# A change to a kernel

A Trainium2 kernel in raw Bass for eight cores. Each change is traced through the code before it is run; then its result is given, and at the end why.

## The inputs

From the reference program:

~~~python
D_MODEL = 2048
BATCH = 4
SEQ = 2048
DEPTH = 1
CHUNK = 64
HG_HEADS = 8
HG_DK = 128
HG_DV = 128
HG_WIDTH = HG_HEADS * HG_DV
AT_HEADS = 16
AT_DH = 64
AT_WIDTH = AT_HEADS * AT_DH
LEFT_CHUNKS = 8
BAND = (LEFT_CHUNKS + 1) * CHUNK
REL_CLIP = 256
N_REL = 2 * REL_CLIP + 1
D_FF = 4 * D_MODEL
N_BRANCH = 2
EPS = 1e-6
D_IN = 4 * HG_WIDTH + 3 * AT_WIDTH + N_BRANCH * D_MODEL
SPLIT_POINTS = (HG_WIDTH, 2 * HG_WIDTH, 3 * HG_WIDTH, 4 * HG_WIDTH,
                4 * HG_WIDTH + AT_WIDTH, 4 * HG_WIDTH + 2 * AT_WIDTH, 4 * HG_WIDTH + 3 * AT_WIDTH)
def setup_inputs(seed: int = 0) -> dict:
    key = jax.random.key(seed)
    ks = jax.random.split(key, 13)
    f32 = jnp.float32
    x = jax.random.normal(ks[0], (BATCH, SEQ, D_MODEL), f32)
    w_in = jax.random.normal(ks[1], (DEPTH, D_MODEL, D_IN), f32) * D_MODEL ** -0.5
    lb_logits = jax.random.normal(ks[2], (DEPTH + 1, HG_WIDTH), f32)
    hg_norm_w = 1.0 + 0.02 * jax.random.normal(ks[3], (DEPTH, HG_DV), f32)
    rel_bias = 0.1 * jax.random.normal(ks[4], (DEPTH, AT_HEADS, N_REL), f32)
    w_branch_a = jax.random.normal(ks[5], (DEPTH, HG_WIDTH, D_MODEL), f32) * HG_WIDTH ** -0.5
    w_branch_b = jax.random.normal(ks[6], (DEPTH, AT_WIDTH, D_MODEL), f32) * AT_WIDTH ** -0.5
    w_out = jax.random.normal(ks[7], (DEPTH, D_MODEL, D_MODEL), f32) * D_MODEL ** -0.5
    norm_mix_w = 1.0 + 0.02 * jax.random.normal(ks[8], (DEPTH, D_MODEL), f32)
    norm_mlp_w = 1.0 + 0.02 * jax.random.normal(ks[9], (DEPTH, D_MODEL), f32)
    w_up = jax.random.normal(ks[10], (DEPTH, D_MODEL, D_FF), f32) * D_MODEL ** -0.5
    w_down = jax.random.normal(ks[11], (DEPTH, D_FF, D_MODEL), f32) * D_FF ** -0.5
    norm_final_w = 1.0 + 0.02 * jax.random.normal(ks[12], (D_MODEL,), f32)
    return {"x": x, "w_in": w_in, "lb_logits": lb_logits, "hg_norm_w": hg_norm_w,
            "rel_bias": rel_bias, "w_branch_a": w_branch_a, "w_branch_b": w_branch_b,
            "w_out": w_out, "norm_mix_w": norm_mix_w, "norm_mlp_w": norm_mlp_w,
            "w_up": w_up, "w_down": w_down, "norm_final_w": norm_final_w}
~~~

## The kernel

This version passes the check below. Parts that the changes do not touch are left out, as marked.

~~~python
from contextlib import ExitStack
import numpy as np
import concourse.bass as bass
import concourse.mybir as mybir
from concourse.bass_utils import run_bass_kernel_spmd
F32 = mybir.dt.float32
BF16 = mybir.dt.bfloat16
AF = mybir.ActivationFunctionType
ALU = mybir.AluOpType
NEG = -30000.0
EPS = 1e-6
QS = 128.0 ** -0.5
SC = 64.0 ** -0.5
SB_LO = 16512
SB_HI = 229344
class Lay:
    def __init__(self, nc):
        self.nc = nc
        self.off = SB_LO
    def room(self, nbytes):
        at = (self.off + 63) // 64 * 64
        self.off = at + nbytes
        assert self.off <= SB_HI, self.off
        return at
    def put(self, name, shape, dtype, at=None):
        n = int(np.prod(shape))
        size = n * (2 if dtype == BF16 else 4)
        if at is None:
            at = self.room(size)
        assert at + size <= SB_HI, (name, at, size)
        t = self.nc.alloc_sbuf_tensor_at(name, [128, n], dtype, offset=at)
        ap = t[:, :]
        if len(shape) == 2:
            ap = ap.rearrange("p (a b) -> p a b", b=shape[1])
        elif len(shape) == 3:
            ap = ap.rearrange("p (a b c) -> p a b c", b=shape[1], c=shape[2])
        return ap
def build_nc():
    nc = bass.Bass("TRN2", target_bir_lowering=False)
    def din(name, shape):
        return nc.dram_tensor(name, shape, F32, kind="ExternalInput").ap()
# ... lines 42 to 55 left out
    rbt_d = din("rbt", [128, 16, 384])
    crep_d = din("crep", [128, 16])
    hb_d = din("hbias", [128, 1])
    out_d = nc.dram_tensor("out", [1024, 2048], F32, kind="ExternalOutput").ap()
    L = Lay(nc)
# ... lines 61 to 69 left out
    lb = L.put("lb", [8], F32)
    oml = L.put("oml", [8], F32)
# ... lines 72 to 77 stand in the diff
    H_off = L.room(32768)
    uT_h0 = L.put("uT_h0", [16, 512], BF16, at=H_off)
    uT_h1 = L.put("uT_h1", [16, 512], BF16, at=H_off + 16384)
    uT_own = L.put("uT_own", [16, 1024], BF16)
    top = L.off
    V_hg = L.put("V_hg", [16, 1024], BF16, at=top)
    L.off = top + 32768
# ... lines 85 to 91 left out
    L.off = top
    hres = L.put("hres", [8, 2048], F32)
    yaT = L.put("yaT", [8, 1024], BF16, at=top + 49152)
    top3 = L.off
    ybT = L.put("ybT", [8, 1024], BF16)
    top2 = L.off
    L.off = top + 32768
# ... lines 99 to 103 left out
    L.off = top3
# ... lines 105 to 109 left out
    Sb = [L.put("Sb_%s" % c, [8, 128], BF16, at=P_off + 2048 * i) for i, c in enumerate("ab")]
    eb_off = L.off
    f_eb = [L.put("f_eb_%s" % c, [512], F32) for c in "abc"]
    h_th = [L.put("h_th_%s" % c, [512], F32, at=(eb_off + 63) // 64 * 64 + 2048 * i) for i, c in enumerate("ab")]
    tok_off = L.off
    b_tok = [L.put("b_tok_%s" % c, [4, 128], BF16) for c in "ab"]
    b_As = [L.put("b_As_%s" % c, [512], BF16) for c in "ab"]
    h_kh = [L.put("h_kh_%s" % c, [512], BF16, at=tok_off + 1024 * i) for i, c in enumerate("ab")]
    h_kt = [L.put("h_kt_%s" % c, [4, 128], BF16, at=tok_off + 2048 + 1024 * i) for i, c in enumerate("ab")]
    b_os = L.put("b_os", [512], BF16)
    S0 = L.put("S0", [8, 128], F32)
    L.off = H_off
    T_s = [L.put("T_s_%s" % c, [8, 128], F32) for c in "ab"]
    f_om = [L.put("f_om_%s" % c, [512], F32) for c in "ab"]
    f_os = L.put("f_os", [512], F32)
    f_en = L.put("f_en", [512], F32)
    assert L.off <= H_off + 16384
    L.off = top
# ... lines 128 to 141 stand in the diff
    Vext.append(L.put("Vext_b", [12, 4, 65], BF16))
    PT.append(L.put("PT_b", [2, 640], BF16))
    assert L.off <= H_off + 16384
    assert L.off <= top + 49152
    L.off = top2
# ... lines 147 to 152 stand in the diff
    hn = [L.put("hn_%s" % c, [2048], BF16) for c in "ab"]
    junk5 = L.put("junk5", [2048], BF16)
# ... lines 155 to 161 left out
    slots.append(L.put("wslot_d", [16, 512], BF16, at=H_off))
    hid = [L.put("hid_%s" % c, [4, 1024], BF16, at=H_off + 16384 + 8192 * i) for i, c in enumerate("ab")]
    wrep = L.put("wrep", [2048], F32, at=top3)
    ost = [L.put("ost_%s" % c, [2048], F32, at=H_off + 32768 + 8192 * i) for i, c in enumerate("abcd")]
    U_F, U_HG, U_AT, U_GT, U_OUT, U_MLP, NU = 2, 4, 12, 18, 34, 39, 71
    def slot_of(u):
        if u < 38:
            return u % 3
# ... lines 170 to 181 stand in the diff
        held[slot_of(u)] += 16
        w_count.append(held[slot_of(u)])
    def t_before(n):
        return 15 * (n // 2) + 8 * (n % 2)
    with ExitStack() as es:
        ps = es.enter_context(nc.psum_tensor("ps", [128, 4096], F32))
        bk = [ps[:, 512 * i:512 * (i + 1)] for i in range(8)]
        def sem(name):
            return es.enter_context(nc.semaphore(name))
        w_in_s = [sem("w_landed_%s" % c) for c in "abcd"]
        c_dma, c_pool, c_dve, c_act = sem("c_dma"), sem("c_pool"), sem("c_dve"), sem("c_act")
        x_in = [sem("x_in_%s" % c) for c in "abcd"]
        wmix_in = sem("wmix_in")
        n_ssq, n_sd, n_rstd, n_xn, n_tp, n_ea, n_ed = [sem("n_" + c) for c in ("ssq", "sd", "rstd", "xn", "tp", "ea", "ed")]
        v_p, v_a, v_d = sem("v_p"), sem("v_a"), sem("v_d")
        hp_f, hp_tr, hp_s = sem("hp_f"), sem("hp_tr"), sem("hp_s")
        ha_th, ha_kt = sem("ha_th"), sem("ha_kt")
        hd_g, hd_P, hd_k, hd_s, hd_one = sem("hd_g"), sem("hd_P"), sem("hd_k"), sem("hd_s"), sem("hd_one")
        (p_q, p_f, p_g, p_tr, p_u, p_A, p_o, p_ms) = [sem("p_" + c) for c in ("q", "f", "g", "tr", "u", "A", "o", "ms")]
        (a_th, a_sq, a_sg, a_lg, a_eb, a_en, a_tok, a_os, a_ln, a_rs) = [
# ... lines 202 to 208 stand in the diff
        g_p, ga_g, gd_a, gd_b, gd_m = sem("g_p"), sem("ga_g"), sem("gd_a"), sem("gd_b"), sem("gd_m")
        h_in = [sem("h_in_%d" % t) for t in range(8)]
        wmlp_in = sem("wmlp_in")
        o_p, o_d = sem("o_p"), sem("o_d")
        m_ssq, m_sd, m_rstd, m_hn, m_tp, m_ea, m_ed = [sem("m_" + c) for c in ("ssq", "sd", "rstd", "hn", "tp", "ea", "ed")]
        u_p, u_r, u_h, y_p, y_d = sem("u_p"), sem("u_r"), sem("u_h"), sem("y_p"), sem("y_d")
        f_w, f_sq2, f_sd2, f_rs2, f_o = sem("f_w"), sem("f_sq2"), sem("f_sd2"), sem("f_rs2"), sem("f_o")
        out_s = [sem("out_%s" % c) for c in "abcd"]
# ... lines 217 to 222 left out
        def seg_of(u, s):
            f = slots[slot_of(u)].rearrange("p k c -> p (k c)")
            return [f[:, s * 2048 + k * 128:s * 2048 + (k + 1) * 128] for k in range(16)]
        def chain(e, out, lhs, rhs, done):
            for i in range(len(lhs)):
                ins = e.matmul(out, lhsT=lhs[i], rhs=rhs[i], start=i == 0, stop=i == len(lhs) - 1)
            ins.then_inc(done, 1)
        def sync_program(e):
# ... lines 231 to 234 left out
            for dst, src in ((lbl, lbl_d), (hgw, hgw_d), (crep, crep_d), (hb, hb_d)):
                e.dma_start(out=dst, in_=src).then_inc(c_dma, 16)
            for i in range(1, 16):
# ... lines 238 to 249 stand in the diff
                e.dma_start(out=hres[:, t, :], in_=xw[1024 + t * 128:1152 + t * 128, :]).then_inc(h_in[t], 16)
            e.dma_start(out=wmlp, in_=wmlp_d).then_inc(wmlp_in, 16)
# ... lines 252 to 258 left out
        def weight_loads(e, u):
            sl, done = slots[slot_of(u)], w_in_s[slot_of(u)]
            if u < U_AT:
                w, i, n = (w_v, u, 8192) if u < U_F else (w_f, u - U_F, 8192) if u < U_HG else (w_hg, u - U_HG, 6144)
                e.dma_start(out=sl.rearrange("p k c -> p (k c)")[:, 0:n], in_=w[i, :, :]).then_inc(done, 16)
            elif u < U_GT:
                e.dma_start(out=sl.rearrange("p k c -> p (k c)"), in_=w_at[u - U_AT, :, :]).then_inc(done, 16)
            elif u < U_OUT:
                e.dma_start(out=sl.rearrange("p k c -> p (k c)")[:, 0:6144], in_=w_gate[u - U_GT, :, :]).then_inc(done, 16)
            elif u < U_MLP:
# ... lines 269 to 272 left out
        def wait_unit_used(e, u):
            if u < U_F:
                e.wait_ge(v_p, 31 + u)
            elif u < U_HG:
                e.wait_ge(hp_f, 8 * (u - U_F + 1))
# ... lines 278 to 286 stand in the diff
                e.wait_ge(u_p, 8 * ((u - U_MLP) // 2 + 1))
            else:
                e.wait_ge(y_p, 8 * ((u - U_MLP) // 2 + 1))
        def pool_program(e):
# ... lines 291 to 321 left out
            for n in range(16):
# ... lines 323 to 328 left out
                else:
                    e.wait_ge(d_T, t_before(n))
                    e.tensor_tensor(out=Sb[par][:, 0, :], in0=T_s[1 - par][:, 7, :],
                                    in1=f_eb[(n - 1) % 3][:, 511:512].broadcast_to([128, 128]), op=ALU.mult).then_inc(l_sb, 1)
                ebc = f_eb[n % 3].rearrange("p (c t) -> p c t", t=64)
                e.wait_ge(a_eb, n + 1)
                for c0, c1 in ((0, 4), (4, 7)):
                    e.wait_ge(d_T, t_before(n) + c1)
                    e.tensor_tensor(out=Sb[par][:, c0 + 1:c1 + 1, :], in0=T_s[par][:, c0:c1, :],
                                    in1=ebc[:, c0:c1, 63:64].broadcast_to([128, c1 - c0, 128]), op=ALU.mult).then_inc(l_sb, 1)
# ... lines 339 to 343 left out
                if n == 11:
                    e.memset(Vext[0][:, :, :, 64:65], 1.0).then_inc(tp_i, 1)
            pool_ya(e, 15)
            e.wait_ge(l_ya, 16)
            e.memset(Vext[1][:, :, :, 64:65], 1.0).then_inc(tp_i, 1)
# ... lines 349 to 355 stand in the diff
            for u in range(21, 38):
                wait_unit_used(e, u - 3)
# ... lines 358 to 364 left out
        def pool_ya(e, n):
            e.wait_ge(d_om, n + 1)
            e.wait_ge(a_sg, n + 1)
            e.tensor_tensor(out=yaT[:, n // 2, (n % 2) * 512:(n % 2) * 512 + 512], in0=f_om[n % 2], in1=f_sg[n % 3],
                            op=ALU.mult).then_inc(l_ya, 1)
        def pe_transpose(e, i):
            e.wait_ge(n_xn, i + 1)
            for half, drained in ((0, n_ea), (1, n_ed)):
# ... lines 373 to 375 left out
                for f in range(8):
                    g = 8 * half + f
                    ins = e.transpose(out=bt[:, f * 128:(f + 1) * 128], in_=xn[i % 2][:, g * 128:(g + 1) * 128], identity=ident_b)
                ins.then_inc(n_tp, 1)
        def tile_cols(i):
            uT, t0 = ublk(i // 4)
            return uT, slice(t0 + (i % 4) * 128, t0 + (i % 4) * 128 + 128)
        def pe_values(e, i):
            uT, ts = tile_cols(i)
# ... lines 385 to 398 left out
        def pe_hist_tr(e, m):
# ... lines 400 to 405 left out
            for j in range(4):
                ins = e.transpose(out=bt[:, j * 128:(j + 1) * 128], in_=h_kh[m % 2][:, j * 128:(j + 1) * 128], identity=ident_b)
            ins.then_inc(hp_tr, 1)
        def pe_hist_s(e, m):
# ... lines 410 to 413 left out
            for j in range(4):
                ins = e.matmul(bk[4 + h % 2][:, 0:128], lhsT=h_kt[m % 2][:, j, :], rhs=V_hg[:, 4 * b + j, h * 128:(h + 1) * 128],
# ... lines 416 to 434 left out
        def own_proj(e, n, s, b, done, part=(0, 16)):
# ... lines 436 to 449 left out
        def pe_q(e, n, part=(0, 16)):
# ... lines 451 to 462 left out
        def pe_tr_A(e, n):
# ... lines 464 to 474 left out
            for j in range(4):
                ins = e.transpose(out=bt[:, j * 128:(j + 1) * 128], in_=kT[:, j * 128:(j + 1) * 128], identity=ident_b)
            ins.then_inc(p_tr, 1)
            for j in range(4):
                cs = slice(j * 128, (j + 1) * 128)
                ins = e.matmul(bk[4][:, cs], lhsT=kT[:, cs], rhs=qT[:, cs], start=True, stop=True)
            ins.then_inc(p_A, 1)
        def pe_u(e, n):
# ... lines 483 to 486 left out
            for c in range(8 - b):
                j, rows = c // 2, slice(c % 2 * 64, c % 2 * 64 + 64)
                ins = e.matmul(bk[5 + c % 2][:, j * 128:(j + 1) * 128], lhsT=b_tok[n % 2][rows, j, :],
                               rhs=V_hg[rows, 8 + 4 * b + j, h * 128:(h + 1) * 128], start=True, stop=True)
            ins.then_inc(p_u, 1)
        def pe_o(e, n):
# ... lines 493 to 497 left out
            for j in range(4):
                e.matmul(bk[7][:, j * 128:(j + 1) * 128], lhsT=V_hg[:, 8 + 4 * b + j, h * 128:(h + 1) * 128],
                         rhs=b_As[n % 2][:, j * 128:(j + 1) * 128], start=True, stop=False)
                for c in (2 * j, 2 * j + 1):
                    ins = e.matmul(bk[7][:, c * 64:(c + 1) * 64], lhsT=Sb[n % 2][:, c, :], rhs=b_qT[n % 2][:, c * 64:(c + 1) * 64],
# ... lines 503 to 509 left out
        def pe_own(e):
# ... lines 511 to 521 left out
            for n in range(16):
                pe_tr_A(e, n)
# ... lines 524 to 603 stand in the diff
                    rows = slice(hh * 64, hh * 64 + 64)
                    out = bk[hh][:, o * 128:(o + 1) * 128] if o < 3 else bk[2 + hh][:, (o - 3) * 128:(o - 2) * 128]
                    ins = e.matmul(out, lhsT=akT[j % 2][rows, kt * 128:(kt + 1) * 128], rhs=aqT[j % 2][rows, qt * 128:(qt + 1) * 128],
                                   start=True, stop=True)
            ins.then_inc(t_s, 1)
        def pe_weighted(e, P):
            j, qt = P // 8, P % 8
# ... lines 611 to 620 stand in the diff
                                   rhs=Vext[j // 2 % 2][:, qt + 4 - o, 2 * (j % 2) + hh, :], start=o == 0, stop=o == 4)
            ins.then_inc(t_o, 1)
# ... lines 623 to 625 left out
        def pe_attn(e):
            for P in range(64):
                j, qt = P // 8, P % 8
# ... lines 629 to 663 stand in the diff
                return i % 4, U_OUT + i // 4
            return 4 + i % 4, (37, 36, 35, 38)[i // 4 - 4]
        def pe_out_group(e, i):
            t, u = out_group(i)
            sl = slots[slot_of(u)]
            if i % 4 == 0:
                e.wait_ge(w_in_s[slot_of(u)], w_count[u])
            if i >= 6:
                e.wait_ge(o_d, i - 5)
            chain(e, bk[i % 6], [mergedT[:, k, t * 128:(t + 1) * 128] for k in range(16)], [sl[:, k, :] for k in range(16)], o_p)
        def pe_hn(e, t):
# ... lines 675 to 677 left out
            for f in range(8):
                ins = e.transpose(out=bk[6].bitcast(BF16)[:, f * 128:(f + 1) * 128], in_=hn[t % 2][:, f * 128:(f + 1) * 128], identity=ident_b)
            ins.then_inc(m_tp, 1)
            if t:
                e.wait_ge(m_ed, t)
            for f in range(8):
                ins = e.transpose(out=bk[7].bitcast(BF16)[:, f * 128:(f + 1) * 128], in_=hn[t % 2][:, (8 + f) * 128:(9 + f) * 128], identity=ident_b)
# ... lines 685 to 691 left out
        def pe_up(e, fb, un):
            half, fi, i = un // 4, un % 4, 8 * fb + un
# ... lines 694 to 706 left out
        def pe_mlp(e):
# ... lines 708 to 711 left out
            for fb in range(16):
# ... lines 713 to 715 left out
                for t in range(8):
# ... lines 717 to 724 left out
                    for k in range(4):
                        for cg in range(4):
                            ins = e.matmul(bk[4 + cg], lhsT=hid[fb % 2][:, k, t * 128:(t + 1) * 128], rhs=sb[:, k, cg * 512:(cg + 1) * 512],
# ... lines 728 to 817 left out
        def act_ms(e, n):
            e.wait_ge(p_ms, n + 1)
            if n:
                e.wait_ge(d_om, n)
            e.activation(out=f_os, in_=bk[4], func=AF.Ln, bias=eps_c[:, 0:1]).then_inc(a_ln, 1)
            e.wait_ge(a_ln, n + 1)
            e.activation(out=f_os, in_=f_os, func=AF.Exp, scale=-0.5).then_inc(a_rs, 1)
        def act_own(e):
# ... lines 826 to 831 left out
            act_exps(e, 0)
            for n in range(16):
# ... lines 834 to 867 stand in the diff
            hist = [qt + 4 - o < 4 for o in range(5)]
            e.wait_ge(t_s, P + 1)
# ... lines 870 to 872 left out
            for o0, o1 in ((3, 5),) if hist[3] == hist[4] else ((3, 4), (4, 5)):
                bias = hb[:, 0:1] if hist[o0] else 0.0
                ins = e.activation(out=PT[P % 2][:, :, o0 * 128:o1 * 128], in_=far[:, :, (o0 - 3) * 128:(o1 - 3) * 128], func=AF.Exp,
                                   bias=bias, scale=SC)
            ins.then_inc(ta_f, 1)
            e.wait_ge(td_s, P + 1)
            first = hist.index(True) if True in hist[0:3] else 3
            for o0, o1 in ((0, first), (first, 3)):
                if o0 < o1:
# ... lines 882 to 905 stand in the diff
        def act_hn_out(e, t):
            e.wait_ge(m_tp, 2 * t + 1)
# ... lines 908 to 914 left out
        def scalar_program(e):
            e.wait_ge(c_dve, 1)
            e.activation(out=lbw[:, 8:16], in_=lbw[:, 0:8], func=AF.Exp, scale=-1.0).then_inc(c_act, 1)
# ... lines 918 to 945 left out
        def dve_norm(e):
# ... lines 947 to 960 left out
            for i in range(16):
                uT, ts = tile_cols(i)
# ... lines 963 to 1014 left out
        def dve_As(e, n):
# ... lines 1016 to 1018 left out
            e.tensor_tensor(out=b_As[n % 2], in0=bk[4], in1=maskA, op=ALU.mult).then_inc(d_As, 1)
        def dve_T(e, n):
            h, b, par = n // 2, n % 2, n % 2
            e.wait_ge(p_u, n + 1)
# ... lines 1023 to 1025 left out
            for c in range(8 - b):
                ub = bk[5 + c % 2][:, (c // 2) * 128:(c // 2 + 1) * 128]
                if c == 0 and b == 0:
                    e.wait_ge(hd_s, h + 1)
                    e.tensor_tensor(out=T_s[par][:, 0, :], in0=S0[:, h, :], in1=ub, op=ALU.subtract).then_inc(d_T, 1)
# ... lines 1031 to 1033 left out
                e.wait_ge(d_T, t_before(n) + c)
                e.scalar_tensor_tensor(out=T_s[par][:, c, :], in0=prev, scalar=eb, in1=ub, op0=ALU.mult, op1=ALU.subtract).then_inc(d_T, 1)
        def dve_om(e, n):
# ... lines 1037 to 1043 stand in the diff
            dve_scan(e, 0)
            dve_hist_s(e, 7)
            dve_kq(e, 0)
            for n in range(16):
                if n + 1 < 16:
                    dve_g(e, n + 1)
                dve_As(e, n)
# ... lines 1051 to 1080 stand in the diff
                e.wait_ge(t_t, P - 1)
            y = bk[4 + P % 2][:, 0:130].rearrange("p (h c) -> p h c", c=65)
            rc = rcp[:, 2 * (P % 2):2 * (P % 2) + 2].rearrange("p (h c) -> p h c", c=1)
            e.reciprocal(rc, y[:, :, 64:65]).then_inc(td_r, 1)
            e.wait_ge(td_r, P + 1)
            e.tensor_tensor(out=ybt[P % 2].rearrange("p (h c) -> p h c", c=64), in0=y[:, :, 0:64], in1=rc.broadcast_to([128, 2, 64]),
# ... lines 1087 to 1097 stand in the diff
                if qt == 0:
                    e.wait_ge(td_b, 2 * (j + 1))
# ... lines 1100 to 1109 stand in the diff
                    dve_bias(e, j + 1)
            dve_weighted(e, 63)
# ... lines 1112 to 1124 stand in the diff
                                op=ALU.add).then_inc(gd_m, 1)
        def dve_down(e, i):
# ... lines 1127 to 1130 left out
            e.tensor_tensor(out=hres[:, t, :], in0=hres[:, t, :], in1=ps[:, 2048:4096], op=ALU.add).then_inc(y_d, 1)
        def dve_square(e, i):
            fb, un = i // 8, i % 8
            half, fi = un // 4, un % 4
# ... lines 1135 to 1137 left out
            elif i == 0:
                e.wait_ge(o_p, 32)
            e.tensor_tensor(out=hid[fb % 2][:, fi, half * 512:(half + 1) * 512], in0=rr[i % 2], in1=rr[i % 2], op=ALU.mult).then_inc(u_h, 1)
# ... lines 1141 to 1163 left out
        def dve_final(e, t):
# ... lines 1165 to 1169 left out
            e.scalar_tensor_tensor(out=ost[t % 4], in0=hres[:, t, :], scalar=rstd7[:, t:t + 1], in1=wrep, op0=ALU.mult,
                                   op1=ALU.mult).then_inc(f_o, 1)
        def vector_program(e):
            e.wait_ge(c_dma, 64)
            e.tensor_tensor(out=lbw[:, 0:8], in0=lbl[:, 8:16], in1=lbl[:, 0:8], op=ALU.subtract).then_inc(c_dve, 1)
            e.wait_ge(c_act, 2)
            e.tensor_scalar(out=lbw, in0=lbw, scalar1=1.0, scalar2=None, op0=ALU.add).then_inc(c_dve, 1)
            e.wait_ge(c_dve, 2)
            e.reciprocal(lb, lbw[:, 0:8]).then_inc(c_dve, 1)
            e.reciprocal(oml, lbw[:, 8:16]).then_inc(c_dve, 1)
            e.wait_ge(c_dve, 4)
# ... lines 1181 to 1188 stand in the diff
            e.wait_ge(ta_p, 64)
            dve_gates(e)
# ... lines 1191 to 1237 left out
def _host_prep(inputs):
# ... lines 1239 to 1241 left out
    hgw = np.ascontiguousarray(np.asarray(inputs["hg_norm_w"], np.float32)[0].reshape(128, 1))
# ... lines 1243 to 1249 left out
    rbt = rb[:, idx]
    invalid = np.broadcast_to((o == 0) & (k >= 64) & (t < 64), idx.shape)
    rbt = np.where(invalid[None], np.float32(NEG), rbt)
    rbt = np.ascontiguousarray(rbt.transpose(1, 0, 2, 3).reshape(128, 16, 384)).astype(np.float32)
    crep = np.ascontiguousarray(np.broadcast_to(rb[:, 512][None, :], (128, 16))).astype(np.float32)
# ... lines 1255 to 1258 left out
        return w.reshape(kt, 128, nb, cols).transpose(2, 1, 0, 3)
    w_hg = np.concatenate([tiles(w_in[:, c:c + 1024], 128) for c in (0, 1024, 3072)], axis=2)
# ... lines 1261 to 1267 stand in the diff
    shared = {
        "w_v": np.ascontiguousarray(tiles(w_in[:, 2048:3072], 512).reshape(2, 128, 8192)),
# ... lines 1270 to 1275 left out
        "lbl": lbl, "hgw": hgw, "wmix": wmix, "wmlp": wmlp, "wfin": wfin, "rbt": rbt, "crep": crep,
    }
    in_maps = []
    for c in range(8):
        b, half = c // 2, c % 2
        xwin = np.zeros((2048, 2048), np.float32)
        if half == 1:
# ... lines 1283 to 1291 left out
def kernel(**inputs):
# ... lines 1293 to 1298 left out
    for c in range(8):
        b, half = c // 2, c % 2
        out[b, half * 1024:(half + 1) * 1024] = res.results[c]["out"]
    return out
~~~

## The check

Each version is built for the chip and then run in the instruction-level simulator with its race detector on. The run must end, and the outputs must be finite and agree with the reference within bounds. A version can fail by a data race, a semaphore race, a deadlock, NaN or inf, wrong values, a read of memory that it has not written, or a refusal by the build. The simulator fills memory that was never written with NaN and refuses most reads of bytes that still belong to an earlier tile.

## Change 1, to the kernel above

~~~diff
--- before.py
+++ after.py
@@ -72,6 +72,7 @@
     hom = L.put("hom", [8], F32)
     lbm = L.put("lbm", [8], F32)
     hgw = L.put("hgw_s", [1], F32)
+    hgwh = L.put("hgwh", [1], F32)
     crep = L.put("crep_s", [16], F32)
     hb = L.put("hb", [1], F32)
     slots = [L.put("wslot_%s" % c, [16, 512], BF16) for c in "abc"]
@@ -128,14 +129,15 @@
     aqT = [L.put("aqT_a", [1024], BF16)]
     akT = [L.put("akT_a", [1536], BF16)]
     Vext = [L.put("Vext_a", [12, 4, 65], BF16)]
-    PT = [L.put("PT_a", [2, 640], BF16)]
+    rbt = [L.put("rbt_a", [2, 384], F32)]
     assert L.off <= top + 16384
     L.off = top + 16384
-    rbt = L.put("rbt_s", [16, 384], F32)
+    PT = [L.put("PT_a", [2, 640], BF16)]
+    rbt += [L.put("rbt_%s" % c, [2, 384], F32) for c in "bc"]
     tmpS = [L.put("tmpS_%s" % c, [2, 384], F32) for c in "ab"]
     ybt = [L.put("ybt_%s" % c, [128], BF16) for c in "ab"]
     rcp = L.put("rcp", [4], F32)
-    assert L.off <= top + 49152
+    assert L.off <= top + 32768
     L.off = H_off
     aqT.append(L.put("aqT_b", [1024], BF16))
     akT.append(L.put("akT_b", [1536], BF16))
@@ -147,6 +149,8 @@
     mergedT = L.put("mergedT", [16, 1024], BF16, at=H_off)
     g_a = [L.put("g_a_%s" % c, [512], F32) for c in "ab"]
     g_b = [L.put("g_b_%s" % c, [512], F32) for c in "ab"]
+    g_a.append(L.put("g_a_c", [512], F32, at=top + 32768))
+    g_b.append(L.put("g_b_c", [512], F32, at=top + 32768 + 2048))
     L.off = top3
     u2T = uT_own
     wmlp = L.put("wmlp_s", [2048], F32)
@@ -170,12 +174,24 @@
         if u == 38:
             return 1
         return (0, 2, 3, 1)[(u - U_MLP) % 4]
-    QK_AT = ((0, 0), (1, 0), (2, 0), (2, 1), (3, 1), (4, 0), (5, 0), (5, 1))
-    V_AT = ((0, 1), (1, 1), (3, 0), (4, 1))
-    def chain_no(j, c):
-        return c if j < 0 else 11 + 8 * j + c
-    def drained_by_act(g):
-        return (g + 1) // 2 if g <= 11 else 6 + (g - 11 + 1) // 2
+    QK_AT = ((0, 0), (1, 0), (1, 1), (2, 1), (3, 0), (4, 0), (4, 1), (5, 1))
+    V_AT = ((0, 1), (2, 0), (3, 1), (5, 0))
+    def at_chain(g):
+        if g < 6:
+            return (("p", 0, 0), ("p", 0, 2), ("p", 0, 3), ("v", 0, 0), ("v", 0, 1), ("v", 0, 2))[g]
+        j, c = (g - 6) // 8, (g - 6) % 8
+        if j % 2 == 0:
+            return (("v", j // 2, 3), ("p", j, 1), ("p", j, 4), ("v", j // 2, 4), ("p", j + 1, 0), ("v", j // 2, 5),
+                    ("p", j + 1, 2), ("p", j + 1, 3))[c]
+        return (("p", j, 1), ("p", j, 4), ("p", j + 1, 0), ("p", j + 1, 2), ("p", j + 1, 3), ("v", j // 2 + 1, 0),
+                ("v", j // 2 + 1, 1), ("v", j // 2 + 1, 2))[c]
+    N_AT = 64
+    def g_buf(i):
+        return 2 if i == 2 else i % 2
+    def g_count(i, part):
+        if i >= 3:
+            return 4 * i + part + 1
+        return 2 * i + part + 1 if part < 2 else 6 + 2 * i + part - 1
     w_count = []
     held = [0, 0, 0, 0]
     for u in range(NU):
@@ -202,7 +218,7 @@
             sem("a_" + c) for c in ("th", "sq", "sg", "lg", "eb", "en", "tok", "os", "ln", "rs")]
         (d_g, d_bb, d_kT, d_qT, d_As, d_T, d_om) = [sem("d_" + c) for c in ("g", "bb", "kT", "qT", "As", "T", "om")]
         l_sb, l_ya = sem("l_sb"), sem("l_ya")
-        rbt_in = sem("rbt_in")
+        rbt_in = [sem("rbt_in_%s" % c) for c in "abc"]
         t_c, t_s, t_o, t_t = [sem("t_" + c) for c in ("c", "s", "o", "t")]
         ta_c, ta_f, ta_p, td_c, td_s, td_r, td_y, td_t, tp_z, tp_i, td_b = [
             sem("t" + c) for c in ("a_c", "a_f", "a_p", "d_c", "d_s", "d_r", "d_y", "d_t", "p_z", "p_i", "d_b")]
@@ -238,12 +254,19 @@
                 if i >= 4:
                     e.wait_ge(n_xn, i - 3)
                 x_tile(i)
-            e.wait_ge(p_o, 16)
-            e.wait_ge(p_u, 16)
-            e.wait_ge(l_ya, 16)
-            e.dma_start(out=rbt, in_=rbt_d).then_inc(rbt_in, 16)
+            for j in range(8):
+                if j == 0:
+                    e.wait_ge(hp_s, 16)
+                elif j == 1:
+                    e.wait_ge(p_o, 16)
+                    e.wait_ge(p_u, 16)
+                elif j >= 3:
+                    e.wait_ge(td_s, 8 * (j - 2))
+                e.dma_start(out=rbt[j % 3], in_=rbt_d[:, 2 * j:2 * j + 2, :]).then_inc(rbt_in[j % 3], 16)
             e.wait_ge(td_t, 64)
-            for t in range(6):
+            for t in (0, 1, 2, 3, 5, 4):
+                if t == 4:
+                    e.wait_ge(gd_m, 3)
                 e.dma_start(out=hres[:, t, :], in_=xw[1024 + t * 128:1152 + t * 128, :]).then_inc(h_in[t], 16)
             e.wait_ge(g_p, 128)
             for t in range(6, 8):
@@ -278,9 +301,9 @@
             elif u < U_AT:
                 e.wait_ge(p_g, 2 * (u - U_HG + 1))
             elif u < U_GT:
-                e.wait_ge(t_c, (11, 27, 32, 43, 59, 64)[u - U_AT])
+                e.wait_ge(t_c, (12, 25, 32, 44, 57, 64)[u - U_AT])
             elif u < U_OUT:
-                e.wait_ge(g_p, 8 * (u - U_GT + 1))
+                e.wait_ge(g_p, 8 * (u - U_GT + 1) if u > U_GT else 10)
             elif u < U_MLP:
                 e.wait_ge(o_p, {34: 4, 35: 28, 36: 24, 37: 20, 38: 32}[u])
             elif (u - U_MLP) % 2 == 0:
@@ -349,7 +372,7 @@
             for P in range(64):
                 e.wait_ge(ta_p, P + 1)
                 e.memset(PT[P % 2][0:64, :, 576:640], 0.0).then_inc(tp_z, 1)
-                for at, u in ((2, 15), (18, 16), (24, 17), (34, 18), (50, 19), (56, 20)):
+                for at, u in ((6, 15), (19, 16), (26, 17), (38, 18), (51, 19), (58, 20)):
                     if P == at:
                         wait_unit_used(e, u - 3)
                         weight_loads(e, u)
@@ -524,80 +547,66 @@
                 if n + 2 < 16:
                     pe_f(e, n + 2)
                 else:
-                    pe_at_chain(e, -1, 3 * (n - 14))
+                    pe_at_chain(e, 3 * (n - 14))
                 if n:
                     pe_o(e, n - 1)
                 pe_u(e, n)
                 if n + 2 < 16:
                     pe_q(e, n + 2, (0, 8))
                 else:
-                    pe_at_chain(e, -1, 3 * (n - 14) + 1)
+                    pe_at_chain(e, 3 * (n - 14) + 1)
                 if n:
                     pe_ms(e, n - 1)
                 if n + 2 < 16:
                     pe_q(e, n + 2, (8, 16))
                     pe_g(e, n + 2)
                 else:
-                    pe_at_chain(e, -1, 3 * (n - 14) + 2)
-            pe_at_chain(e, -1, 6)
+                    pe_at_chain(e, 3 * (n - 14) + 2)
             pe_o(e, 15)
-            pe_at_chain(e, -1, 7)
+            pe_at_chain(e, 6)
             pe_ms(e, 15)
-            for c in range(8, 11):
-                pe_at_chain(e, -1, c)
-        def at_bank(j, c):
-            return bk[c % 3] if j < 0 and c < 8 else bk[6 + chain_no(j, c) % 2]
+        def at_bank(g):
+            return bk[g % 3] if g < 6 else bk[6 + g % 2]
         def wait_at_drained(e, g):
-            if drained_by_act(g + 1) > drained_by_act(g):
-                e.wait_ge(ta_c, drained_by_act(g + 1))
-            else:
-                e.wait_ge(td_c, g + 1 - drained_by_act(g + 1))
-        def pe_at_chain(e, j, c):
-            g = chain_no(j, c)
-            if j < 0 and c < 3:
-                e.wait_ge((a_th, a_sq, a_sg)[c], 16)
-            elif j < 0 and c < 8:
+            e.wait_ge(td_c if g % 2 else ta_c, g // 2 + 1)
+        def pe_at_chain(e, g):
+            if g < 3:
+                e.wait_ge((a_th, a_sq, a_sg)[g], 16)
+            elif g < 6:
                 wait_at_drained(e, g - 3)
-            elif j < 0 and c == 8:
+            elif g == 6:
                 e.wait_ge(d_T, t_before(16))
-            elif j < 0 and c == 9:
+            elif g == 7:
                 e.wait_ge(d_om, 16)
             else:
                 wait_at_drained(e, g - 2)
-            if c < 5:
-                p = j + 1
-                i, half = QK_AT[p]
-                if c == 0 and half == 0:
-                    e.wait_ge(w_in_s[slot_of(U_AT + i)], w_count[U_AT + i])
-                f = slots[slot_of(U_AT + i)].rearrange("p k c -> p (k c)")
+            if g in (0, 10, 19, 32, 42, 51):
+                u = U_AT + (0, 10, 19, 32, 42, 51).index(g)
+                e.wait_ge(w_in_s[slot_of(u)], w_count[u])
+            kind, n, c = at_chain(g)
+            i, half = (QK_AT if kind == "p" else V_AT)[n]
+            f = slots[slot_of(U_AT + i)].rearrange("p k c -> p (k c)")
+            if kind == "p":
                 w0 = half * 4096 + (0 if c < 2 else 2048)
                 uT, t0 = ublk(2 + c if c < 2 else c - 1)
-                chain(e, at_bank(j, c), [f[:, w0 + k * 128:w0 + (k + 1) * 128] for k in range(16)],
+                chain(e, at_bank(g), [f[:, w0 + k * 128:w0 + (k + 1) * 128] for k in range(16)],
                       [uT[:, k, t0:t0 + 512] for k in range(16)], t_c)
             else:
-                quarter, two = (0, c - 5) if j < 0 else (j // 2 + 1, 3 * (j % 2) + c - 5)
-                i, half = V_AT[quarter]
-                if (j, c) == (2, 5):
-                    e.wait_ge(w_in_s[slot_of(U_AT + i)], w_count[U_AT + i])
-                f = slots[slot_of(U_AT + i)].rearrange("p k c -> p (k c)")
-                for w in (2 * two, 2 * two + 1):
-                    uT, ts = tile_cols(4 + w)
-                    out = at_bank(j, c)[:, (w % 2) * 256:(w % 2) * 256 + 256]
+                for w in range(2):
+                    uT, ts = tile_cols(4 + 2 * c + w)
                     for k in range(16):
-                        ins = e.matmul(out, lhsT=uT[:, k, ts], rhs=f[:, half * 4096 + k * 256:half * 4096 + (k + 1) * 256],
-                                       start=k == 0, stop=k == 15)
+                        ins = e.matmul(at_bank(g)[:, w * 256:w * 256 + 256], lhsT=uT[:, k, ts],
+                                       rhs=f[:, half * 4096 + k * 256:half * 4096 + (k + 1) * 256], start=k == 0, stop=k == 15)
                 ins.then_inc(t_c, 1)
         def pe_scores(e, P):
             j, qt = P // 8, P % 8
             if P:
                 e.wait_ge(td_s, P)
                 e.wait_ge(ta_f, P)
-            else:
-                e.wait_ge(ta_c, 4)
-                e.wait_ge(td_c, 4)
-            if P and qt == 0:
-                wait_at_drained(e, chain_no(j - 1, 3))
-                wait_at_drained(e, chain_no(j - 1, 4))
+            if qt in (0, 4):
+                last = 8 * j + (5 if j % 2 else 2) if qt == 0 else 8 * j + (7 if j % 2 else 8)
+                wait_at_drained(e, max(last, 5))
+                wait_at_drained(e, max(last, 5) - 1)
             for o in range(5):
                 kt = qt + 4 - o
                 for hh in range(2):
@@ -611,10 +620,13 @@
             e.wait_ge(tp_z, P + 1)
             if P >= 2:
                 e.wait_ge(td_t, P - 1)
-            if j % 2 == 0 and qt == 0:
-                wait_at_drained(e, chain_no(j - 1, 7 if j else 10))
-                wait_at_drained(e, chain_no(j - 1, 6 if j else 9))
+            else:
+                e.wait_ge(a_ln, 16)
                 e.wait_ge(tp_i, 2)
+            if j % 2 == 0 and qt in (0, 2, 4, 6):
+                last = {0: 8 * j + 5, 2: 8 * j + 6, 4: 8 * j + 9, 6: 8 * j + 11}[qt]
+                wait_at_drained(e, last)
+                wait_at_drained(e, last - 1)
             for hh in range(2):
                 for o in range(5):
                     ins = e.matmul(bk[4 + P % 2][:, hh * 65:hh * 65 + 65], lhsT=PT[P % 2][:, hh, o * 128:(o + 1) * 128],
@@ -629,35 +641,38 @@
                 pe_scores(e, P)
                 if P:
                     pe_weighted(e, P - 1)
-                if j < 6 or (j == 6 and qt < 5):
-                    pe_at_chain(e, j, qt)
-                elif j == 7 and qt in (1, 4):
-                    pe_gate(e, 0, (qt - 1) // 3)
+                if P + 7 < N_AT:
+                    pe_at_chain(e, P + 7)
+                elif P < 63:
+                    pe_gate(e, (P - 57) // 2, (P - 57) % 2)
                 if P:
                     pe_at_tr(e, P - 1)
             pe_weighted(e, 63)
             pe_at_tr(e, 63)
         def pe_gate(e, i, part):
             m, ts = i // 2, slice((i % 2) * 512, (i % 2) * 512 + 512)
-            b = 4 * (1 - i % 2) + (part + 2) % 4
+            b = 6 + part if i < 3 and part < 2 else 4 * (i % 2) + part
             sl = slots[slot_of(U_GT + m)].rearrange("p k c -> p (k c)")[:, 0:6144].rearrange("p (k c) -> p k c", c=128)
             if i % 2 == 0 and part == 0:
                 e.wait_ge(w_in_s[slot_of(U_GT + m)], w_count[U_GT + m])
-            if i >= 2:
-                if part < 2:
+            if part < 2:
+                if i == 0:
+                    wait_at_drained(e, 62 + part)
+                elif i < 3:
+                    e.wait_ge(ga_g, 2 * (i - 1) + part + 1)
+                elif i >= 5:
                     e.wait_ge(ga_g, 2 * (i - 2) + part + 1)
-                else:
-                    e.wait_ge(gd_a if part == 2 else gd_b, i - 1)
-            elif i == 0 and part < 2:
-                wait_at_drained(e, 62 + part)
+            elif i == 1:
+                e.wait_ge(ga_g, 3 + part)
+            elif i >= 2:
+                e.wait_ge(gd_a if part == 2 else gd_b, i - 1)
             k0, n, src = ((0, 16, uT_own), (16, 16, uT_own), (32, 8, yaT), (40, 8, ybT))[part]
             chain(e, bk[b], [sl[:, k0 + k, :] for k in range(n)], [src[:, k, ts] for k in range(n)], g_p)
         def pe_gates(e):
             e.wait_ge(l_ya, 16)
+            e.wait_ge(td_t, 64)
             for i in range(32):
-                for part in range(2 if i == 0 else 0, 4):
-                    if i == 0 and part == 2:
-                        e.wait_ge(td_t, 64)
+                for part in range(2 if i < 3 else 0, 4):
                     pe_gate(e, i, part)
         def out_group(i):
             if i < 16:
@@ -834,34 +849,31 @@
                 if n + 1 < 16:
                     act_th(e, n + 1)
                 else:
-                    act_at_drain(e, -1, 0)
+                    act_at_drain(e, 0)
                 act_tok(e, n)
                 if n + 1 < 16:
                     act_silu_q(e, n + 1)
                     act_silu_g(e, n + 1)
                     act_ln(e, n + 1)
                 else:
-                    act_at_drain(e, -1, 2)
+                    act_at_drain(e, 2)
                 if n:
                     act_square(e, n - 1)
                 if n + 1 < 16:
                     act_exps(e, n + 1)
                 if n:
                     act_ms(e, n - 1)
-            act_at_drain(e, -1, 4)
-            act_at_drain(e, -1, 6)
+            act_at_drain(e, 4)
             act_square(e, 15)
             act_ms(e, 15)
-        def at_drain_to(j, c):
-            if c < 5:
-                p = j + 1
-                return (aqT[p % 2][:, c * 512:(c + 1) * 512] if c < 2 else akT[p % 2][:, (c - 2) * 512:(c - 1) * 512]), at_bank(j, c)
-            quarter, two = (0, c - 5) if j < 0 else (j // 2 + 1, 3 * (j % 2) + c - 5)
-            return (Vext[quarter % 2][:, 2 * two:2 * two + 2, :, 0:64],
-                    at_bank(j, c).rearrange("p (a b d) -> p a b d", b=4, d=64))
-        def act_at_drain(e, j, c):
-            dst, src = at_drain_to(j, c)
-            e.wait_ge(t_c, chain_no(j, c) + 1)
+        def at_drain_to(g):
+            kind, n, c = at_chain(g)
+            if kind == "p":
+                return (aqT[n % 2][:, c * 512:(c + 1) * 512] if c < 2 else akT[n % 2][:, (c - 2) * 512:(c - 1) * 512]), at_bank(g)
+            return Vext[n % 2][:, 2 * c:2 * c + 2, :, 0:64], at_bank(g).rearrange("p (a b d) -> p a b d", b=4, d=64)
+        def act_at_drain(e, g):
+            dst, src = at_drain_to(g)
+            e.wait_ge(t_c, g + 1)
             e.activation(out=dst, in_=src, func=AF.Copy).then_inc(ta_c, 1)
         def act_probs(e, P):
             j, qt = P // 8, P % 8
@@ -882,24 +894,25 @@
                     bias = hb[:, 0:1] if hist[o0] else 0.0
                     ins = e.activation(out=PT[P % 2][:, :, o0 * 128:o1 * 128], in_=tmpS[P % 2][:, :, o0 * 128:o1 * 128], func=AF.Exp, bias=bias)
             ins.then_inc(ta_p, 1)
+        def act_gate(e, i, part):
+            b = 6 + part if i < 3 else 4 * (i % 2) + part
+            e.wait_ge(g_p, g_count(i, part))
+            e.activation(out=(g_b if part else g_a)[g_buf(i)], in_=bk[b], func=AF.Tanh, scale=0.5).then_inc(ga_g, 1)
         def act_attn(e):
-            e.wait_ge(l_ya, 16)
-            act_at_drain(e, -1, 8)
-            act_at_drain(e, -1, 10)
             for P in range(64):
-                j, qt = P // 8, P % 8
+                if P == 1:
+                    e.wait_ge(l_ya, 16)
                 act_probs(e, P)
-                if qt % 2 == 1 and (j < 6 or (j == 6 and qt <= 5)):
-                    act_at_drain(e, j, qt - 1)
+                if P + 6 < N_AT:
+                    if P % 2 == 0:
+                        act_at_drain(e, P + 6)
+                elif P >= 58:
+                    act_gate(e, (P - 58) // 2, (P - 58) % 2)
         def act_gates(e):
-            for i in range(32):
-                b = 4 * (1 - i % 2)
-                if i >= 2:
-                    e.wait_ge(gd_m, i - 1)
-                e.wait_ge(g_p, 4 * i + 1)
-                e.activation(out=g_a[i % 2], in_=bk[b + 2], func=AF.Sigmoid).then_inc(ga_g, 1)
-                e.wait_ge(g_p, 4 * i + 2)
-                e.activation(out=g_b[i % 2], in_=bk[b + 3], func=AF.Sigmoid).then_inc(ga_g, 1)
+            for i in range(3, 32):
+                e.wait_ge(gd_m, i - 1)
+                act_gate(e, i, 0)
+                act_gate(e, i, 1)
         def act_hn(e, t):
             e.wait_ge(o_d, 13 + t if t < 4 else 25 + t)
             act_norm_row(e, t, hres[:, t, :], junk5, ssq5, sd5, m_ssq, m_sd)
@@ -1037,7 +1050,7 @@
             e.wait_ge(a_rs, n + 1)
             if n >= 2:
                 e.wait_ge(l_ya, n - 1)
-            e.scalar_tensor_tensor(out=f_om[n % 2], in0=bk[7], scalar=hgw[:, 0:1], in1=f_os, op0=ALU.mult, op1=ALU.mult).then_inc(d_om, 1)
+            e.scalar_tensor_tensor(out=f_om[n % 2], in0=bk[7], scalar=hgwh[:, 0:1], in1=f_os, op0=ALU.mult, op1=ALU.mult).then_inc(d_om, 1)
         def dve_own(e):
             dve_hist_s(e, 6)
             dve_g(e, 0)
@@ -1051,30 +1064,31 @@
                 if n + 1 < 16:
                     dve_scan(e, n + 1)
                 else:
-                    dve_at_drain(e, -1, 1)
+                    dve_at_drain(e, 1)
                 dve_T(e, n)
                 if n + 1 < 16:
                     dve_kq(e, n + 1)
                 if n:
                     dve_om(e, n - 1)
-            dve_at_drain(e, -1, 3)
-            dve_at_drain(e, -1, 5)
-            dve_at_drain(e, -1, 7)
+            dve_at_drain(e, 3)
+            dve_at_drain(e, 5)
             dve_om(e, 15)
-        def dve_at_drain(e, j, c):
-            dst, src = at_drain_to(j, c)
-            e.wait_ge(t_c, chain_no(j, c) + 1)
+        def dve_at_drain(e, g):
+            dst, src = at_drain_to(g)
+            e.wait_ge(t_c, g + 1)
             e.tensor_copy(dst, src).then_inc(td_c, 1)
         def dve_scores(e, P):
             e.wait_ge(t_s, P + 1)
             if P >= 2:
                 e.wait_ge(ta_p, P - 1)
             near = ps[:, 0:1024].rearrange("p (h x) -> p h x", x=512)[:, :, 0:384]
-            e.scalar_tensor_tensor(out=tmpS[P % 2], in0=near, scalar=SC, in1=rbt[:, 2 * (P // 8):2 * (P // 8) + 2, :], op0=ALU.mult,
+            e.scalar_tensor_tensor(out=tmpS[P % 2], in0=near, scalar=SC, in1=rbt[P // 8 % 3], op0=ALU.mult,
                                    op1=ALU.add).then_inc(td_s, 1)
         def dve_bias(e, j):
-            for hd in (2 * j, 2 * j + 1):
-                e.tensor_scalar(out=rbt[:, hd, :], in0=rbt[:, hd, :], scalar1=crep[:, hd:hd + 1], scalar2=None, op0=ALU.subtract).then_inc(td_b, 1)
+            e.wait_ge(rbt_in[j % 3], 16 * (j // 3 + 1))
+            for hh in range(2):
+                e.tensor_scalar(out=rbt[j % 3][:, hh, :], in0=rbt[j % 3][:, hh, :], scalar1=crep[:, 2 * j + hh:2 * j + hh + 1], scalar2=None,
+                                op0=ALU.subtract).then_inc(td_b, 1)
         def dve_weighted(e, P):
             e.wait_ge(t_o, P + 1)
             if P >= 2:
@@ -1087,11 +1101,9 @@
                             op=ALU.mult).then_inc(td_y, 1)
         def dve_at_tr(e, P):
             e.wait_ge(t_t, P + 1)
-            e.tensor_copy(ybT[:, P // 8, (P % 8) * 128:(P % 8 + 1) * 128], bk[4 + P % 2].bitcast(BF16)[:, 512:640]).then_inc(td_t, 1)
+            e.tensor_scalar(out=ybT[:, P // 8, (P % 8) * 128:(P % 8 + 1) * 128], in0=bk[4 + P % 2].bitcast(BF16)[:, 512:640], scalar1=0.5,
+                            scalar2=None, op0=ALU.mult).then_inc(td_t, 1)
         def dve_attn(e):
-            e.wait_ge(l_ya, 16)
-            dve_at_drain(e, -1, 9)
-            e.wait_ge(rbt_in, 16)
             dve_bias(e, 0)
             for P in range(64):
                 j, qt = P // 8, P % 8
@@ -1100,10 +1112,10 @@
                 dve_scores(e, P)
                 if P:
                     dve_weighted(e, P - 1)
-                if qt and qt % 2 == 0 and (j < 6 or (j == 6 and qt <= 4)):
-                    dve_at_drain(e, j, qt - 1)
-                elif j and qt == 0 and j <= 6:
-                    dve_at_drain(e, j - 1, 7)
+                if P == 1:
+                    e.wait_ge(l_ya, 16)
+                if P % 2 == 1 and P + 6 < N_AT:
+                    dve_at_drain(e, P + 6)
                 if P:
                     dve_at_tr(e, P - 1)
                 if qt == 5 and j < 7:
@@ -1112,13 +1124,13 @@
             dve_at_tr(e, 63)
         def dve_gates(e):
             for i in range(32):
-                b, u = 4 * (1 - i % 2), i % 2
+                b, u = 4 * (i % 2) + 2, g_buf(i)
                 e.wait_ge(ga_g, 2 * i + 1)
-                e.wait_ge(g_p, 4 * i + 3)
-                e.tensor_tensor(out=g_a[u], in0=g_a[u], in1=bk[b], op=ALU.mult).then_inc(gd_a, 1)
+                e.wait_ge(g_p, g_count(i, 2))
+                e.scalar_tensor_tensor(out=g_a[u], in0=g_a[u], scalar=1.0, in1=bk[b], op0=ALU.add, op1=ALU.mult).then_inc(gd_a, 1)
                 e.wait_ge(ga_g, 2 * i + 2)
-                e.wait_ge(g_p, 4 * i + 4)
-                e.tensor_tensor(out=g_b[u], in0=g_b[u], in1=bk[b + 1], op=ALU.mult).then_inc(gd_b, 1)
+                e.wait_ge(g_p, g_count(i, 3))
+                e.scalar_tensor_tensor(out=g_b[u], in0=g_b[u], scalar=1.0, in1=bk[b + 1], op0=ALU.add, op1=ALU.mult).then_inc(gd_b, 1)
                 e.wait_ge(gd_a, i + 1)
                 e.wait_ge(gd_b, i + 1)
                 e.tensor_tensor(out=mergedT[:, i // 2, (i % 2) * 512:(i % 2) * 512 + 512], in0=g_a[u], in1=g_b[u],
@@ -1181,8 +1193,9 @@
             e.tensor_scalar(out=hom, in0=oml, scalar1=0.5, scalar2=None, op0=ALU.mult).then_inc(c_dve, 1)
             e.wait_ge(c_dve, 5)
             e.tensor_tensor(out=lbm, in0=lb, in1=hom, op=ALU.add).then_inc(c_dve, 1)
+            e.tensor_scalar(out=hgwh, in0=hgw, scalar1=0.5, scalar2=None, op0=ALU.mult).then_inc(c_dve, 1)
             dve_norm(e)
-            e.wait_ge(c_dve, 6)
+            e.wait_ge(c_dve, 7)
             dve_hist(e)
             dve_own(e)
             dve_attn(e)
@@ -1261,7 +1274,7 @@
     w_qk = np.concatenate([tiles(w_in[:, c:c + 1024], 128) for c in (4096, 5120)], axis=2).reshape(8, 128, 4096)
     w_av = tiles(w_in[:, 6144:7168], 256).reshape(4, 128, 4096)
     w_at = np.stack([np.concatenate(two, axis=1) for two in (
-        (w_qk[0], w_av[0]), (w_qk[1], w_av[1]), (w_qk[2], w_qk[3]), (w_av[2], w_qk[4]), (w_qk[5], w_av[3]), (w_qk[6], w_qk[7]))])
+        (w_qk[0], w_av[0]), (w_qk[1], w_qk[2]), (w_av[1], w_qk[3]), (w_qk[4], w_av[2]), (w_qk[5], w_qk[6]), (w_av[3], w_qk[7]))])
     w_gate = np.concatenate([tiles(w_in[:, 7168:9216], 128), tiles(w_in[:, 9216:11264], 128),
                              tiles(inputs["w_branch_a"][0], 128), tiles(inputs["w_branch_b"][0], 128)], axis=2)
     w_down = np.asarray(inputs["w_down"], np.float32)[0].reshape(16, 4, 128, 2048).transpose(0, 2, 1, 3)
~~~

### Trace

1. Hunks in order.
- New `hgwh` [1] F32.
- `PT_a` moves to `top + 16384`; `rbt` becomes three [2,384] buffers.
- `g_a_c`, `g_b_c` go at `top + 32768`.
- `at_chain` replaces `chain_no` and `drained_by_act`; `g_buf`, `g_count` and a `rbt_in` list are new.
- Sync loads bias per j and reorders the `hres` loads.
- `wait_unit_used` constants and the Pool load points P change.
- PE chain order, banks, score, weighted and gate waits change.
- ACT and DVE drains alternate by parity; Sigmoid becomes Tanh; 0.5 is folded into `hgwh` and `ybT`.
- The host repacks `w_at`.

2. Does `at_chain` cover everything once? g 0..5 give p0 c0,c2,c3 and v0 c0..c2. j=0 (g 6..13): v0 c3, p0 c1, p0 c4, v0 c4, p1 c0, v0 c5, p1 c2, p1 c3. j=1 (14..21): p1 c1,c4, p2 c0,c2,c3, v1 c0..c2. j=6 ends at 61 with p7 c3; g=62,63 are p7 c1,c4. That is 40 + 24 = 64 = `N_AT`.

3. Weights. The new `w_at` is (qk0,av0),(qk1,qk2),(av1,qk3),(qk4,av2),(qk5,qk6),(av3,qk7), which matches `QK_AT` and `V_AT`. First uses: p1 at 10, v1 at 19, p4 at 32, p5 at 42, v3 at 51, as in the wait tuple. Last uses: v0 c5 at 11, p2 c4 at 24, p3 c4 at 31, v2 c5 at 43, p6 c4 at 56, g=63. The counts 12, 25, 32, 44, 57, 64 are exact.

4. Can Pool's loads stall the ring? PE issues g=P+7 at iteration P. u=15 at P=6 needs t_c 12, reached at P=4; u=18 at 38 needs 44, reached at 36; u=20 at 58 needs 64, reached at 56. Unit 15 is first used at g=32, P=25. Each load point is later than its release and earlier than its use.

5. Drain counters. ACT takes g=0,2,4, then P+6 on even P up to 62; DVE takes 1,3,5, then odd up to 63. Each totals 32, so `g // 2 + 1` is right. At P=1, g=8 waits for g=6, drained by ACT after `act_probs(0)`; at P=2, g=9 waits for g=7, drained by DVE at P=1 after `weighted(0)` and `l_ya` 16. Pool reaches `l_ya` 16 from `d_om` 16, which needs nothing from the attention loop over P. No cycle.

6. Does PE read q, k and v only after their drains? Scores: qt=0 uses c0,c2,c3. j=0 takes max(2,5)=5; j=1 takes 13 (10,12,13); j=2 takes 18. At qt=4, j=0 takes 8 (g=7,8) and j=1 takes 15 (14,15). Values, j even: qt=0 needs kt 0..5, through 8j+5; qt=2 needs c3 at 8j+6; qt=4 needs c4 at 8j+9; qt=6 needs c5 at 8j+11. All match. j odd reads the same completed quarter.

7. Overwrites: p2 c0 (g=16) is issued at P=9, after scores 0..7 read p0, and its drain waits t_c 17. The Trainium skill's tensor-engine page says matmuls complete in program order, so those reads are over. v2 c0 (g=35) at P=28 follows `weighted(15)`. p3 c0 (g=26) at P=19 follows score 15.

8. Early start: banks 0..3 at `pe_scores(0)`. Chains 0..5 sat in banks 0..2; waits for g=5 and g=4 mean ta_c 3 and td_c 3. ACT's third drain (`act_at_drain(e, 4)`) follows `act_tok(15)`, so transpose reads are also past. Bank 4: `weighted(0)` waits `a_ln` 16, the last Ln over `bk[4]`. Bank 5 was read by `dve_T`, and g=6 already waited `d_T` 120. Bank 7: g=7 waits `d_om` 16. Clean.

9. SBUF moves. `V_hg` occupies top..+32768, history half first. First half: 2048+3072+6272+3072 = 14464 of 16384. Second: 2560+6144+6144+512+16 = 15376 of 16384. `PT_a` and `tmpS` now lie over own values: those under `PT_a` are last read by `pe_o(14)` and `pe_u(14)`, those under `tmpS` by `pe_o(15)` and `pe_u(15)`. Their writers wait t_s 1, incremented by a later matmul, and PE order makes it sufficient. `rbt_b` and `rbt_c` wait `p_o` 16 and `p_u` 16. `rbt_a` waits `hp_s` 16; the line incrementing `hp_s` is left out, so its total is unseen. `PT_b` covers `f_om_b` and `f_os`; ACT writes it at P=1, after `l_ya` 16. `aqT_b` is first written at P=4, later still. `ybT` is first written by DVE at P=1 after its own `l_ya` wait.

10. Bias ring: j=3 waits td_s 8, when all reads of `rbt[0]` are done; DVE has by then passed rbt_in[0] at 16, and waits 32 for j=3. At j=6 the count is 48. Only one DMA per semaphore is in flight. `dve_bias(3)` runs at P=21, well after td_s 8.

11. Gates. P=57..62 issue i=0,1,2 parts 0,1 on banks 6,7, g_p 1..6. `pe_gates` then gives i=0 parts 2,3 counts 7,8; i=1: 9,10; i=2: 11,12; i=3 starts at 13. `g_count` returns 7 for (0,2), 12 for (2,3), 13 for (3,0). Unit 18 ends at 10, unit 19 at 16; both match `wait_unit_used`.

12. Gate banks. i=0 parts 2,3 use 2,3 after td_t 64. i=1 parts 2,3 use 6,7, holding i=2 parts 0,1, so ga_g 5 and 6 are required; `3 + part` gives them. i=2 reuses 2,3 after gd_a/gd_b 1. i=3 uses 4,5 (free by td_t 64) and 6,7 after gd 2. i=4 parts 0,1 use 0,1, last read before td_t 64. i=5 waits ga_g 7 and 8, the reads of i=3. i=31 waits ga_g 59 and 60, those of i=29. ACT's P=58 gate needs g_p 1 from PE at P=57; PE's P=61 needs ga_g 3 from ACT at P=60. No cycle.

13. Gate buffers: i=0,1,2 take 0,1,2 unshared. i=3 rewrites 1 after gd_m 2; i=4 rewrites 0 after gd_m 3. `g_a_c`/`g_b_c` lie in `hres` row 4; sync waits gd_m 3 before that load. ACT's writes at P=62 and P=63 come long after `l_ya`.

14. Arithmetic: sigmoid(x) = 0.5(tanh(x/2)+1). `(g + 1) * bank` doubles it; `hgwh` halves `yaT`, and `ybT` is halved in its copy. Each new scalar_tensor_tensor has one PSUM input, within the PSUM page's limit. `hgwh` is the seventh `c_dve` increment and the wait is 7, before `dve_om` reads it.

15. Left-out lines: the first wait of the output projection is unseen; final gate banks swap halves, but every chain there reads all 16 `mergedT` blocks. `hgwh` adds 64 bytes below `top`; the total cannot be formed.

16. No fault was met. The riskiest new access is `PT_a`/`tmpS` over live `V_hg`, closed by `e.wait_ge(t_s, P + 1)` together with PE completion order. The remaining doubt is the unseen `hp_s` total and the output stage's waits. The forecast is a pass.

Verdict before the run: it passes the check (chance of passing: 85 in 100).

### Result

The version passed the check. It also gave the right result on a Trainium2 chip.

## Why change 1 passed

A near version failed with a data race:

~~~text
RaceCondition: Single-core race (core 0)
READ(akT_b_131) without proper synchronization with prior op WRITE(akT_b_131) which is DVE instruction #383, but this READ is only synchronized with DVE instructions through #382.
Prior Instruction I-15742 : DVE TensorCopy out=[dt.bfloat16@akT_b_131_set+512:[[1536, 128], [1, 512]]] in=[dt.float32@ps_set+3584:[[4096, 128], [1, 512]]]  update:S[td_c]++1
Current Instruction I-3609 :  PE Matmult out=[dt.float32@ps_set:[[4096, 128], [1, 128]]] in=[dt.bfloat16@aqT_b_130_set:[[1024, 64], [1, 128]], dt.bfloat16@akT_b_131_set+512:[[1536, 64], [1, 128]]] start_tensor_calc=True stop_tensor_calc=True tile_size=(64, 128) tile_position=(0, 0) 
~~~

From that version to this one:

~~~diff
--- before.py
+++ after.py
@@ -605,5 +605,5 @@
                 e.wait_ge(ta_f, P)
             if qt in (0, 4):
-                last = 8 * j + (0 if j % 2 else 2) if qt == 0 else 8 * j + (7 if j % 2 else 8)
+                last = 8 * j + (5 if j % 2 else 2) if qt == 0 else 8 * j + (7 if j % 2 else 8)
                 wait_at_drained(e, max(last, 5))
                 wait_at_drained(e, max(last, 5) - 1)
@@ -1275,5 +1275,5 @@
     w_av = tiles(w_in[:, 6144:7168], 256).reshape(4, 128, 4096)
     w_at = np.stack([np.concatenate(two, axis=1) for two in (
-        (w_qk[0], w_av[0]), (w_qk[1], w_av[1]), (w_qk[2], w_qk[3]), (w_av[2], w_qk[4]), (w_qk[5], w_av[3]), (w_qk[6], w_qk[7]))])
+        (w_qk[0], w_av[0]), (w_qk[1], w_qk[2]), (w_av[1], w_qk[3]), (w_qk[4], w_av[2]), (w_qk[5], w_qk[6]), (w_av[3], w_qk[7]))])
     w_gate = np.concatenate([tiles(w_in[:, 7168:9216], 128), tiles(w_in[:, 9216:11264], 128),
                              tiles(inputs["w_branch_a"][0], 128), tiles(inputs["w_branch_b"][0], 128)], axis=2)
~~~

It holds because the scores of each pair wait, at qt=0 and qt=4, for the last drains that they and the tiles after them need. The tightest place is `pe_scores` at P=8 (j=1, qt=0). There `akT` block c3 of pair 1 is chain g=13, drained by DVE out of bank 7, and the chains PE has already issued do not cover it: g=13 waited only for g=11 (`td_c` 6) and g=14 only for g=12 (`ta_c` 7). The guard is `8 * j + (5 if j % 2 else 2)`, which gives 13, so PE waits for `td_c` 7 and `ta_c` 7.

The near version had 0 in place of 5, so `last` was 8 and the waits were for g=8 and g=7, that is `ta_c` 5 and `td_c` 4. Its message fits exactly: a DVE TensorCopy from `ps` at element 3584 (bank 7) into `akT_b` at 512 (block c3), with `S[td_c]++1`, against a PE Matmult reading `akT_b` at 512, which is kt=4, o=0, hh=0. DVE was covered only through the preceding instruction.

The rule comes from the message and the code: each reader must be covered, by its own wait or by one that its engine made earlier, up to the count of the drain that wrote its bytes.

The near version also kept the old `w_at` packing against the new `QK_AT` and `V_AT`, so that quarter 1 of the values, for one, would be computed from `w_qk[2]`; the message printed reports only the race.

The trace in hindsight. The forecast was right. Step 6 decided it: it took 13 for j=1 from chains 10, 12 and 13, the place where the near version raced, and step 3 matched the repacked `w_at` against `QK_AT` and `V_AT`, the other differing lines. One figure in step 6 is loose: qt=0 alone reads value tiles kt 0..4, and kt 0..5 is what qt=0 and qt=1 need together, which that wait covers. 

Step 9 left open the `hp_s` total and step 15 the first wait of the output projection, both on left-out lines. The pass shows that this run met no hazard at either; the right result on the chip is a separate result and not an inference from the simulator.

To carry over. When producer chains are reordered and drained by alternating engines, recompute for every consumer the highest chain number it reads on each engine, and check that its own waits reach both counts, since the producer chains' bank waits can trail by one drain.
